# A change to a kernel

A Trainium2 kernel in raw Bass. Each change is traced through the code before it is run; then its result is given, and at the end why.

## The inputs

From the reference program:

~~~python
D_MODEL = 2048
BATCH = 1
SEQ = 512
DEPTH = 1
DEC_BATCH = 8
DEC_SEQ = 4
PAST_LEN = 2048
PAGE_SIZE = 128
EPS = 1e-6
D_RNN = D_MODEL // 2
LRU_BLOCKS = 16
LRU_BLOCK_W = D_RNN // LRU_BLOCKS
CONV_W = 4
LRU_C = 8.0
MLA_HEADS = 16
Q_LORA = D_MODEL // 4
KV_LORA = D_MODEL // 8
NOPE_DIM = 128
ROPE_DIM = 64
V_DIM = 128
ROPE_THETA = 10000.0
Q_BLOCK = 128
MEM_TOKENS = 256
MEM_HEADS = 4
MEM_HEAD_DIM = D_MODEL // 8
N_BRANCH = 3
PEER_HEADS = 8
PEER_KEYS = 128
PEER_EXPERTS = PEER_KEYS * PEER_KEYS
PEER_KEY_DIM = 128
PEER_TOPK = 16
PEER_BLOCK = 128
kernel_name = "hybrid_rglru_mla_mem_peer_step"
~~~

The reference program's inputs, by name, type and shape:

~~~text
x_prompt: float32 [1, 512, 2048]
x_sample: float32 [8, 4, 2048]
cache_mla_ckv: float32 [160, 128, 256]
cache_mla_krope: float32 [160, 128, 64]
cache_mem_k: float32 [8, 256, 4, 256]
cache_mem_v: float32 [8, 256, 4, 256]
state_lru_h: float32 [8, 1024]
state_lru_conv: float32 [8, 3, 1024]
page_table: int32 [8, 16]
mem_prompt: float32 [1, 256, 2048]
g_mix: float32 [2048]
w_in: float32 [2048, 10048]
conv_w: float32 [4, 1024]
conv_b: float32 [1024]
w_rec_a: float32 [16, 64, 64]
b_rec_a: float32 [1024]
w_rec_x: float32 [16, 64, 64]
b_rec_x: float32 [1024]
lru_lambda: float32 [1024]
w_o_lru: float32 [1024, 2048]
g_q_a: float32 [512]
w_q_b: float32 [512, 16, 192]
g_kv_a: float32 [256]
w_kv_b: float32 [256, 16, 256]
w_o_mla: float32 [2048, 2048]
g_mem: float32 [2048]
w_mem_k: float32 [2048, 4, 256]
w_mem_v: float32 [2048, 4, 256]
w_o_mem: float32 [1024, 2048]
w_out: float32 [2048, 2048]
g_ffn: float32 [2048]
w_peer_query: float32 [2048, 8, 2, 128]
peer_sub_keys: float32 [8, 2, 128, 128]
peer_u: float32 [16384, 2048]
peer_v: float32 [16384, 2048]
g_final: float32 [2048]
~~~

## The kernel

This version passes the check below. Parts that the changes do not touch are left out, as marked.

~~~python
from contextlib import ExitStack
import numpy as np
import concourse.bass as bass
from concourse import mybir
F32 = mybir.dt.float32
U32 = mybir.dt.uint32
I32 = mybir.dt.int32
ALU = mybir.AluOpType
ACT = mybir.ActivationFunctionType
AX = mybir.AxisListType
ds = bass.ds
P = 128
D = 2048
SETUP = 16 * 11
KD = D // P
SEQ = 512
NB = 8
NS = 4
SAMP = NB * NS
T = SEQ + SAMP
HALF = T // 2
NRNN = 8
MLA_H = 16
ROPE = 64
PAGES = 16
PAST = PAGES * P
MEM = 256
MEM_H = 4
PH = 8
TOPK = 16
EPS = 1e-6
MLA_SCALE = (128 + 64) ** -0.5
MEM_SCALE = 256 ** -0.5
GELU_A = 0.044715
GELU_S = 0.7978845608028654
SLOT = 2048
NROWS = 4
DENSE = 2
EXPERTS = 128 * 128
TILES = {3: 128, 4: 32, 2: 128, 0: 128, 1: 128}
A_TILES, B_TILES = (3, 4), (0, 1, 2)
A_LO, A_N, B_N = 3 * P, P + SAMP, 3 * P
PAIRS = (3, 4, 2, 0, 1)
JOBS = (("u", 3), ("u", 4), ("v", 3), ("v", 4), ("u", 2), ("v", 2), ("v", 0), ("v", 1))
FINAL = (3, 4, 2, 0, 1)
ELEMS = {2: (0, 128), 0: (128, 256)}
HELD = 72
NBUF = 4
RING = 5
TILE = 2048
GR, QM, QA, CKV, KROPE, XR, NPROJ = 0, 8, 16, 20, 22, 23, 31
HT = 0
PROJ = HT + KD * T
OMLA = PROJ + (NPROJ + 1) * T
RINGAT = OMLA + KD * T
SCR = RINGAT + RING * SLOT
NSCR = 7032
ARENA = SCR + NSCR
MN = OMLA
MEMK = MN + KD * MEM
MEMV = MEMK + 8 * MEM
PROJ_ORDER = [XR + c for c in range(8)] + [GR + c for c in range(8)] + [QA, QA + 1, QA + 2, QA + 3, CKV, CKV + 1, KROPE] + [QM + c for c in range(8)]
def proj_pair(n):
    return n % 3 if n < 16 else (n + 1) % 2
class Count:
    def __init__(self, sem):
        self.sem, self.base, self.k, self.i, self.per = sem, 0, 0, None, 0
    def value(self):
        n = self.base + self.k
        return n if self.i is None else self.i * self.per + n
    def up(self, eng, ins):
        self.k += 1
        ins.then_inc(self.sem, 1)
        eng.wait_ge(self.sem, self.value())
    def enter(self, i, per):
        self.base += self.k
        self.k, self.i, self.per = 0, i, per
    def leave(self, n):
        assert self.k == self.per, (self.sem, self.k, self.per)
        self.base += n * self.per
        self.k, self.i = 0, None
class Stream:
    def __init__(self):
        self.n, self.last, self.landed, self.plan = 0, {}, [0] * RING, {}
# ... lines 85 to 87 left out
        before = [self.landed[s] for s in slots]
# ... lines 89 to 113 left out
PLAN = plan_stream()
STAGES = (("mla_v", 2), ("merge_a", 80), ("out_a", 16), ("query_a", 16), ("merge_b", 80), ("out_b", 16), ("query_b", 16))
FIRST, WEIGHTS = {}, 0
# ... lines 117 to 119 left out
def merge_tile(M):
    if M < 16:
        return FIRST["merge_a"] + 5 * M
    return FIRST["merge_b"] + 5 * (M - 16)
def idx_count(t, r):
    return 4 * PAIRS.index(t) + r // 32 + 1
def build(nc, A, O):
    with ExitStack() as ctx:
        def sb(name, shape, dt=F32):
            return ctx.enter_context(nc.sbuf_tensor(name, shape, dt))
        def sem(name):
            return ctx.enter_context(nc.semaphore(name))
# ... lines 132 to 137 left out
        psum = ctx.enter_context(nc.psum_tensor("psum", [P, 8, 512], F32))
# ... lines 139 to 145 left out
        NVEC = pos
# ... lines 147 to 150 left out
        def v(name, j=0, n=None):
            o, m = at[name]
            return vec[:, o + j:o + j + (n or m - j)]
        def region(off, *shape):
            n = int(np.prod(shape))
            r = arena[:, off:off + n]
            if len(shape) == 2:
                return r.rearrange("p (a b) -> p a b", a=shape[0])
            if len(shape) == 3:
                return r.rearrange("p (a b c) -> p a b c", a=shape[0], b=shape[1])
            return r
        def halves(ap):
            return ap.rearrange("p (a b) -> p a b", a=2)
# ... lines 164 to 177 left out
        W = SEQ + NB * 5
        T1, T2, T3, RA, RU = (region(S0 + 2048 + 576 + n * W, W) for n in range(5))
        LOUT = S0 + 2048 + 576 + 5 * W
# ... lines 181 to 234 left out
        TK = SCR + 2304 + 2 * D
        idx_3, idx_4 = region(TK, P).bitcast(U32), region(TK + P, P).bitcast(U32)
        w_a = region(TK + 2 * P, 2, P)
        idx_s, w_s = region(TK + 4 * P, SAMP).bitcast(U32), region(TK + 4 * P + SAMP, SAMP)
        steps = region(TK + 4 * P + 2 * SAMP, TOPK)
        tsum_a = region(TK + 4 * P + 2 * SAMP + TOPK, 2 * PH)
        assert TK + 4 * P + 2 * SAMP + TOPK + 2 * PH <= SCR + NSCR
        acts_3, atmp_3 = ones[:, :], pages[:, :].bitcast(F32)
        acts_s, atmp_s, gather4 = newmask[:, 0:32], newmask[:, 32:64], newmask[:, 64:96]
        x1_b = region(0, 3, D)
        hf_b = region(PROJ, 3, D)
# ... lines 246 to 251 left out
        BK = PROJ + 3 * D
# ... lines 253 to 262 left out
        def kept_scores(t, u):
            n = 16 * t + u
            return kept[:, n, :] if n < 26 else kept_rest[:, n - 26, :]
        BX = 3 * D
# ... lines 267 to 277 left out
        IDX = {3: idx_3, 4: idx_4, 0: idx_b[:, 0, :], 1: idx_b[:, 1, :], 2: idx_b[:, 2, :]}
        WT = {3: w_a[:, 0, :], 4: w_a[:, 1, :], 0: w_b[:, 0, :], 1: w_b[:, 1, :], 2: w_b[:, 2, :]}
        FIN = {3: lone, 4: x1_s, 0: x1_b[:, 0, :], 1: x1_b[:, 1, :], 2: x1_b[:, 2, :]}
        products = nc.dram_tensor("products", (DENSE * P * EXPERTS, 1), F32, kind="Internal").ap()
        product_cols = products.rearrange("(t p e) o -> p t (e o)", t=DENSE, p=P)
        x1_park = nc.dram_tensor("x1_park", (A_N, D), F32, kind="Internal").ap()
        hf4_park = nc.dram_tensor("hf4_park", (SAMP, D), F32, kind="Internal").ap()
        stage_idx = sb("stage_idx", [P, 16], U32)
        def three(ap):
            return ap.rearrange("p (a n) -> p a n", a=3)
        def four(ap):
            return ap.rearrange("p (a n) -> p a n", a=4)
        def merge_view(M, ap):
            return ap if M < 16 else three(ap)
        def gate(M, j):
            if M < 16:
                return region(SCR + (3 * (M % 2) + j) * A_N, A_N)
            return (proj, hT)[M % 2][:, 3 * j:3 * j + 3, A_LO:SEQ]
        def merge_bank(M, k):
            return psum[:, 2 + 3 * (M % 2) + k, 0:A_N if M < 16 else B_N]
        def gate_bank(M, j):
            return psum[:, (3 * M + j) % 2, 0:A_N if M < 16 else B_N]
        def pair(n):
            return psum[:, 2 * n:2 * n + 2, 0:HALF]
        S = {}
        def s(name):
            if name not in S:
                S[name] = sem(name)
            return S[name]
# ... lines 307 to 310 left out
        def _(sp_):
# ... lines 312 to 314 left out
            def tile(name, j, i, src, n=TILE):
                g = PLAN[name]
                if i is None:
                    eng.wait_ge(ring_used, RING + g["free"][j])
                else:
                    eng.wait_ge(ring_used, i * g["per"] + (RING + g["base"] + j + 1 - g["per"] + g["slack"]))
                eng.dma_start(slots[g["slots"][j]][:, 0:n], src).then_inc(ring_landed[g["slots"][j]], 16)
# ... lines 322 to 335 left out
            def weights(stage, i, src):
                n = FIRST[stage] + i
                if n >= 4:
                    eng.wait_ge(s("w_used"), n - 3)
                eng.dma_start(w_slots[n % 4], src).then_inc(ring_landed[n % 4], 16)
# ... lines 341 to 361 left out
            eng.wait_ge(s("y_stored"), 80)
        first_row, c = {}, 0
        for job in JOBS:
            first_row[job] = c
            c += TILES[job[1]]
        V0 = first_row["v", 2]
        assert V0 % NBUF == 0
        V_ROWS = len(v_rows)
        def place(c):
            if c < V0:
                return rows[c % NBUF], s(f"row_landed{c % NBUF}"), 16 * (c // NBUF + 1)
            r = c - V0
            before = V0 // NBUF if r % V_ROWS < NBUF else 0
            return v_rows[r % V_ROWS], s(f"row_landed{r % V_ROWS}"), 16 * (before + r // V_ROWS + 1)
        @block.gpsimd
        def _(pool):
# ... lines 378 to 395 left out
            for table, t in JOBS:
                if (table, t) == ("u", 4):
                    pool.wait_ge(s("idx_ready"), idx_count(4, 127))
                    for q in range(4):
                        pool.dma_start(idx_s[32 * q:32 * q + 32], idx_4[0:SAMP, 32 * q:32 * q + 32]).then_inc(s("spread"), 16)
                    pool.wait_ge(s("spread"), 128)
                if (table, t) == ("v", 4):
                    pool.wait_ge(s("w_a_ready"), 1)
                    for q in range(4):
                        pool.dma_start(w_s[32 * q:32 * q + 32], w_a[0:SAMP, 1, 32 * q:32 * q + 32]).then_inc(s("spread"), 16)
                n = TILES[t]
                e0, e1 = ELEMS.get(t, (0, 0)) if table == "v" else (0, 0)
                asked = e0
                idx = idx_s if t == 4 else IDX[t]
                for r in range(n):
                    c = first_row[table, t] + r
                    row, landed, _n = place(c)
                    if table == "u" and t != 4 and r % 32 == 0:
# ... lines 414 to 426 left out
                    if (table, t, r) == ("u", 3, 3):
                        pool.wait_ge(s("parked"), 48)
                        for q in range(4):
                            pool.dma_start(lone_s[32 * q:32 * q + 32], hf4_park.rearrange("p (k n) -> p k n", k=KD)).then_inc(s("spread"), 16)
                    if (table, t, r) == ("u", 4, 3):
                        pool.wait_ge(s("rows_used"), first_row["u", 4])
                        pool.dma_start(lone, x1_park[0:P]).then_inc(s("sum3_landed"), 16)
                    if (table, t, r) == ("v", 2, HELD):
# ... lines 435 to 446 left out
        def _(pe):
            mm = nc.tensor.matmul
            def use(name, j, i=None):
                g = PLAN[name]
                n = g["before"][j] + g["step"][j]
                pe.wait_ge(ring_landed[g["slots"][j]], n if i is None else i * g["step"][j] + n)
                return slots[g["slots"][j]]
            def spin(bank, n, width=512):
                for _ in range(n):
                    mm(psum[:, bank, 512 - width:512], ones[:, :], hT[:, 0, 0:width], start=True, stop=True)
            def cols(out, w, rhs, start, stop):
                for a in range(2):
                    last = mm(out[:, a, :], w, rhs[:, a * HALF:(a + 1) * HALF], start=start, stop=stop)
                return last
            def square_sums(name, nk, out, sq, width):
                for k in range(nk):
                    pe.wait_ge(s(name + "_squared"), k + 1)
                    for a, o in enumerate(out):
                        last = mm(o, ones[:, :], sq(k)[:, a * width:(a + 1) * width], start=(k == 0), stop=(k == nk - 1))
                    last.then_inc(s(name + "_summed"), 1)
# ... lines 467 to 470 left out
            def project(n):
                w = use(f"proj{n}", 0)
                if n >= 3:
                    stored = n - 2 if n < 17 else n - 1
                    pe.wait_ge(s("proj_stored"), stored + RING)
                for k in range(KD):
                    last = cols(pair(proj_pair(n)), w[:, k * P:(k + 1) * P], hT[:, k, :], k == 0, k == KD - 1)
                last.then_inc(ring_used, 1)
            def mem_sums(lo, hi):
                for k in range(lo, hi):
                    pe.wait_ge(s("mem_squared"), k + 1)
                    mm(psum[:, 6, 0:MEM], ones[:, :], mem_sq[k % 8], start=(k == 0), stop=(k == KD - 1)).then_inc(s("mem_summed"), 1)
            def lru_gates(c):
                pe.wait_ge(s("conv_done"), c + 1)
                if c >= 1:
                    pe.wait_ge(s("gate_tanh"), 2 * c)
                cols(pair(2), bd[:, c, :], proj[:, XR + c, :], True, True)
                cols(pair(3), bd[:, 8 + c, :], proj[:, XR + c, :], True, True).then_inc(s("gates_ready"), 1)
# ... lines 489 to 659 left out
            def turn_out(b):
                pe.wait_ge(s("smla_scaled"), b + 1)
                for c in range(2):
                    last = nc.tensor.transpose(psum[:, 7, 256 + 64 * c:320 + 64 * c], ob[:, c * P:(c + 1) * P], ident[0:64, 0:64])
                last.then_inc(s("smla_out_turned"), 1)
# ... lines 665 to 682 left out
                def weigh_pages(g):
                    pe.wait_ge(s("smla_pT"), 5 * b + g + 1)
                    if g == 0 and b >= 1:
                        pe.wait_ge(s("smla_stored"), b)
                    for j in range(4):
                        pg = 4 * g + j
                        last = mm(psum[0:64, 7, 0:256], spT[:, pg, :], page_buf[:, pg, 384:640], start=(pg == 0), stop=False)
                    last.then_inc(s("past_used"), 1)
# ... lines 691 to 706 left out
            def weight(n):
                pe.wait_ge(ring_landed[n % 4], PLAN["end"]["landed"][n % 4] + 16 * (n // 4 + 1))
                return w_slots[n % 4]
# ... lines 710 to 719 left out
            def merge(M):
                lo, hi = (A_LO, T) if M < 16 else (0, A_LO)
                first = merge_tile(M)
                def prod(w, off, src, k0, n, out, signal):
                    for k in range(n):
                        last = mm(out, w[:, (off + k) * P:(off + k + 1) * P], src[:, k0 + k, lo:hi], start=(k == 0), stop=(k == n - 1))
                    last.then_inc(signal, 1)
                w = weight(first)
                if M >= 1:
                    pe.wait_ge(s("gate_done"), 3 * M - 1)
                prod(w, 0, hT, 0, KD, gate_bank(M, 0), s("w_used"))
                w = weight(first + 1)
                if M >= 1:
                    pe.wait_ge(s("gate_done"), 3 * M)
                prod(w, 0, hT, 0, KD, gate_bank(M, 1), s("w_used"))
                w = weight(first + 2)
                if M >= 2:
                    pe.wait_ge(s("merge_step"), 5 * (M - 1))
                if M == 17:
                    pe.wait_ge(s("qT_stored"), 16)
                if M == 16:
                    pe.wait_ge(s("ranked"), 16)
                    pe.wait_ge(s("scores_kept"), 16)
                prod(w, 0, proj, GR, 8, merge_bank(M, 0), s("lru_ready"))
                prod(w, 8, proj, QM, 8, merge_bank(M, 1), s("w_used"))
                w = weight(first + 3)
                pe.wait_ge(s("gate_done"), 3 * M + 1)
                prod(w, 0, hT, 0, KD, gate_bank(M, 2), s("w_used"))
                w = weight(first + 4)
                prod(w, 0, omla, 0, KD, merge_bank(M, 2), s("w_used"))
            for M in range(16):
                merge(M)
            pe.wait_ge(s("merge_step"), 80)
            for n in range(4):
                for q in range(4):
                    w = weight(FIRST["out_a"] + 4 * n + q).rearrange("p (k n) -> p k n", k=4)
                    for ti, t in enumerate(A_TILES):
                        r = TILES[t]
                        if q == 0 and n >= 2:
                            pe.wait_ge(s("x1_stored"), 2 * (n - 2) + ti + 1)
                        for k in range(4):
                            last = mm(psum[0:r, 4 + 2 * (n % 2) + ti, :], merged_a[:, 4 * q + k, ti * P:ti * P + r], w[:, k, :],
                                      start=(q == 0 and k == 0), stop=(q == 3 and k == 3))
                    last.then_inc(s("w_used"), 1)
            for ti, (t, hf) in enumerate(((3, lone), (4, hf_4))):
                r = TILES[t]
                pe.wait_ge(s("hf_done"), ti + 1)
                for g in range(4):
                    u = 4 * ti + g
                    if u >= 2:
                        pe.wait_ge(s("hfT_stored"), u - 1)
                    for j in range(4):
                        last = nc.tensor.transpose(psum[:, 5 + u % 2, j * P:j * P + r], hf[0:r, (4 * g + j) * P:(4 * g + j + 1) * P], ident[0:r, 0:r])
                    last.then_inc(s("hf_turned"), 1)
            pe.wait_ge(s("hfT_stored"), 8)
            pe.wait_ge(s("keys_landed"), 16)
            for u in range(17):
                if u < 16:
                    w = weight(FIRST["query_a"] + u)
                    if u >= 2:
                        pe.wait_ge(s("qT_stored"), u - 1)
                    for k in range(KD):
                        last = mm(psum[:, 5 + u % 2, 0:A_N], w[:, k * P:(k + 1) * P], hfT_a[:, k, :], start=(k == 0), stop=(k == KD - 1))
                    last.then_inc(s("w_used"), 1)
                if u >= 1:
                    q = u - 1
                    pe.wait_ge(s("qT_stored"), q + 1)
                    if q >= 2:
                        pe.wait_ge(s("ranked"), q - 1)
                        pe.wait_ge(s("scores_kept"), q - 1)
                    for ti, t in enumerate(A_TILES):
                        r = TILES[t]
                        last = mm(psum[0:r, ((7, 2), (3, 4))[ti][q % 2], 0:P], qT_a[:, q % 2, ti * P:ti * P + r], keysT_a[:, q, :], start=True, stop=True)
                    last.then_inc(s("scored"), 1)
            for M in range(16, 32):
                merge(M)
            pe.wait_ge(s("merge_step"), 160)
            for n in range(4):
                for q in range(4):
                    w = weight(FIRST["out_b"] + 4 * n + q).rearrange("p (k n) -> p k n", k=4)
                    for t in B_TILES:
                        if q == 0 and n >= 2:
                            pe.wait_ge(s("x1_stored"), 8 + 3 * (n - 2) + t + 1)
                        for k in range(4):
                            last = mm(psum[:, 3 * (n % 2) + t, :], merged_b[:, 4 * q + k, t * P:(t + 1) * P], w[:, k, :],
                                      start=(q == 0 and k == 0), stop=(q == 3 and k == 3))
                    last.then_inc(s("w_used"), 1)
            pe.wait_ge(s("x1_stored"), 8 + 12)
            for t in B_TILES:
                pe.wait_ge(s("hf_done"), 2 + t + 1)
                for g in range(4):
                    u = 4 * t + g
                    if u >= 4:
                        pe.wait_ge(s("hfT_stored"), 8 + u - 3)
                    for j in range(4):
                        last = nc.tensor.transpose(psum[:, u % 4, j * P:(j + 1) * P], hf_b[:, t, (4 * g + j) * P:(4 * g + j + 1) * P], ident)
                    last.then_inc(s("hf_turned"), 1)
            pe.wait_ge(s("hfT_stored"), 8 + 12)
            pe.wait_ge(s("keys_landed"), 32)
            for u in range(17):
                if u < 16:
                    w = weight(FIRST["query_b"] + u)
                    if u >= 2:
                        pe.wait_ge(s("qT_stored"), 16 + u - 1)
                    for k in range(KD):
                        last = mm(psum[:, u % 2, 0:B_N], w[:, k * P:(k + 1) * P], hfT_b[:, k, :], start=(k == 0), stop=(k == KD - 1))
                    last.then_inc(s("w_used"), 1)
                if u >= 1:
                    q = u - 1
                    pe.wait_ge(s("qT_stored"), 16 + q + 1)
                    if q >= 2:
                        pe.wait_ge(s("ranked"), 16 + q - 1)
                        pe.wait_ge(s("scores_kept"), 16 + 2 * (q - 1))
                    for t in B_TILES:
                        last = mm(psum[:, (4 if t < 2 else 2) + q % 2, t * P:(t + 1) * P], qT_b[:, q % 2, t * P:(t + 1) * P], keysT_b[:, q, :], start=True, stop=True)
                    last.then_inc(s("scored"), 1)
            U_LANDED = [PLAN["end"]["landed"][j] + 16 * len(range(j, WEIGHTS, 4)) for j in range(4)]
            for n in range(256):
                b, k0 = n // 8, 2 * (n % 8)
                pe.wait_ge(ring_landed[n % 4], U_LANDED[n % 4] + 16 * (n // 4 + 1))
                for t in range(DENSE):
# ... lines 841 to 854 left out
        def _(act):
# ... lines 856 to 868 left out
            def squares(name, nk, src, width, landed=None):
                for k in range(nk):
                    if landed:
                        landed(k)
                    if k >= 2:
                        act.wait_ge(s(name + "_summed"), k - 1)
                    a_((T1, T2)[k % 2][:, 0:width], src(k), ACT.Square).then_inc(s(name + "_squared"), 1)
            def root(name, r):
                act.wait_ge(s(name + "_inv"), 1)
                a_(r, r, ACT.Sqrt).then_inc(s(name + "_rms"), 1)
# ... lines 879 to 885 left out
            def mem_squares(lo, hi):
                for k in range(lo, hi):
                    if k >= 8:
                        act.wait_ge(s("mem_summed"), k - 7)
                    a_(mem_sq[k % 8], mn[:, k, :], ACT.Square).then_inc(s("mem_squared"), 1)
            def conv_input(c):
                act.wait_ge(s("proj_stored"), c + 1 + RING)
                if c >= 1:
                    act.wait_ge(s("conv_done"), c)
                else:
                    act.wait_ge(s("xp_zeroed"), 1)
                a_(xp[:, 3:], proj[:, XR + c, 0:SEQ], ACT.Copy).then_inc(s("xp_copied"), 1)
# ... lines 898 to 957 left out
            def exp(out, in_, bias, scale, total, signal):
                return a_(out, in_, ACT.Exp, bias=bias, scale=scale, accum_out=total).then_inc(signal, 1)
# ... lines 960 to 1030 left out
            def gates(M):
                for j, after in enumerate((1, 2, 4)):
                    act.wait_ge(s("w_used"), merge_tile(M) + after)
                    if j == 0 and M >= 2:
                        act.wait_ge(s("merge_step"), 5 * (M - 1))
                    a_(gate(M, j), merge_view(M, gate_bank(M, j)), ACT.Tanh, scale=0.5).then_inc(s("gate_done"), 1)
            def square(name, t, out, src):
                a_(out, src, ACT.Square, accum_out=v("e", t, 1)[0:TILES[t]]).then_inc(s(name + "_squared"), 1)
            def norm_root(name, t, turn):
                act.wait_ge(s(name + "_inv"), turn + 1)
                r = v("s", t, 1)[0:TILES[t]]
                a_(r, r, ACT.Sqrt).then_inc(s(name + "_rms"), 1)
            for M in range(16):
                gates(M)
            act.wait_ge(s("w_used"), FIRST["out_a"])
            act.dma_start(keysT_a, A["keysT"]).then_inc(s("keys_landed"), 16)
            act.wait_ge(s("x1_stored"), 7)
            square("ffn", 3, lone, x1_3)
            act.wait_ge(s("x1_stored"), 8)
            square("ffn", 4, hf_4[0:SAMP], x1_4[0:SAMP])
            norm_root("ffn", 3, 0)
            norm_root("ffn", 4, 1)
            act.dma_start(x1_park[0:P], x1_3).then_inc(s("parked"), 16)
            act.dma_start(x1_park[P:A_N], x1_4[0:SAMP]).then_inc(s("parked"), 16)
            act.wait_ge(s("hf_done"), 2)
            act.dma_start(hf4_park, hf_4[0:SAMP]).then_inc(s("parked"), 16)
            for u in range(8):
                g, lo, r = u % 4, (u // 4) * P, (P, SAMP)[u // 4]
                act.wait_ge(s("hf_turned"), u + 1)
                a_(hfT_a[:, 4 * g:4 * g + 4, lo:lo + r], four(psum[:, 5 + u % 2, :])[:, :, 0:r], ACT.Copy).then_inc(s("hfT_stored"), 1)
            act.wait_ge(s("parked"), 48)
            for u in range(17):
                if u < 16:
                    act.wait_ge(s("w_used"), FIRST["query_a"] + u + 1)
                    if u >= 2:
                        act.wait_ge(s("scored"), u - 1)
                    a_(qT_a[:, u % 2, :], psum[:, 5 + u % 2, 0:A_N], ACT.Copy).then_inc(s("qT_stored"), 1)
                if u >= 1:
                    act.wait_ge(s("scored"), u)
                    a_(scores_s[0:SAMP, u - 1, :], psum[0:SAMP, (3, 4)[(u - 1) % 2], 0:P], ACT.Copy).then_inc(s("scores_kept"), 1)
            def gelu_tanh(turn, x):
                act.wait_ge(s("gelu_in"), turn + 1)
                a_(x, x, ACT.Tanh, scale=GELU_S).then_inc(s("gelu_tanh"), 1)
            for M in range(16, 32):
                gates(M)
                if M == 24:
                    act.wait_ge(s("top_shifted"), 1)
                    a_(w_a, w_a, ACT.Exp).then_inc(s("top_exp"), 1)
                if M == 25:
                    gelu_tanh(0, atmp_3)
                if M == 28:
                    gelu_tanh(1, atmp_s)
            act.wait_ge(s("w_used"), FIRST["out_b"])
            act.wait_ge(s("merge_step"), 160)
            for t in B_TILES:
                act.dma_start(x1_b[:, t, :], A["x_tok"][t * P:(t + 1) * P, :]).then_inc(s("x_tok_landed"), 16)
            act.dma_start(gain_b, A["g_ffn"].broadcast_to([P, D])).then_inc(s("gain_landed"), 16)
            act.dma_start(keysT_b, A["keysT"]).then_inc(s("keys_landed"), 16)
            for t in B_TILES:
                act.wait_ge(s("x1_stored"), 8 + 10 + t)
                square("ffn", t, hf_b[:, t, :], x1_b[:, t, :])
            for t in B_TILES:
                norm_root("ffn", t, 2 + t)
            for u in range(12):
                t, g = u // 4, u % 4
                act.wait_ge(s("hf_turned"), 8 + u + 1)
                a_(hfT_b[:, 4 * g:4 * g + 4, t * P:(t + 1) * P], four(psum[:, u % 4, :]), ACT.Copy).then_inc(s("hfT_stored"), 1)
            act.dma_start(x1_s[0:SAMP], x1_park[P:A_N]).then_inc(s("x_tok_landed"), 16)
            for u in range(17):
                if u < 16:
                    act.wait_ge(s("w_used"), FIRST["query_b"] + u + 1)
                    if u >= 2:
                        act.wait_ge(s("scored"), 16 + u - 1)
                    a_(qT_b[:, u % 2, :], psum[:, u % 2, 0:B_N], ACT.Copy).then_inc(s("qT_stored"), 1)
                if u >= 1:
                    act.wait_ge(s("scored"), 16 + u)
                    for t in range(2):
                        a_(kept_scores(t, u - 1), psum[:, 4 + (u - 1) % 2, t * P:(t + 1) * P], ACT.Copy).then_inc(s("scores_kept"), 1)
            act.dma_start(gain_f, A["g_final"].broadcast_to([P, D])).then_inc(s("gain_landed"), 16)
            for b in range(32):
                g = b % 2
                act.wait_ge(s("w_used"), WEIGHTS + 8 * b + 8)
                if b >= 2:
                    act.wait_ge(s(f"products_stored{g}"), 16 * (b // 2))
                for t in range(DENSE):
                    a_(product_buf[:, g, t, :], psum[:, 4 + DENSE * g + t, :], ACT.Copy).then_inc(s("products_copied"), 1)
                act.wait_ge(s("products_copied"), DENSE * (b + 1))
                act.dma_start(product_cols[:, :, 512 * b:512 * b + 512], product_buf[:, g]).then_inc(s(f"products_stored{g}"), 16)
                if b == 17:
                    act.wait_ge(s("top_shifted"), 2)
                    a_(w_b, w_b, ACT.Exp).then_inc(s("top_exp"), 1)
                if b == 21:
# ... lines 1123 to 1136 left out
        def _(dve):
            V = nc.vector
            own = Count(s("dve_step"))
            def do(ins):
                own.up(dve, ins)
# ... lines 1142 to 1147 left out
            def norm(name, sums, r, nk, nf, x, gain):
                dve.wait_ge(s(name + "_summed"), nk)
                do(V.tensor_scalar(r, sums, 1.0 / nf, EPS, ALU.mult, ALU.add))
                V.reciprocal(r, r).then_inc(s(name + "_inv"), 1)
                dve.wait_ge(s(name + "_rms"), 1)
                for k in range(nk):
                    V.scalar_tensor_tensor(x(k), x(k), v(gain, k, 1), r, ALU.mult, ALU.mult).then_inc(s(name + "_normed"), 1)
# ... lines 1155 to 1167 left out
            def keep_proj(n):
                dve.wait_ge(ring_used, n + 1 + RING)
                V.tensor_tensor(halves(proj[:, PROJ_ORDER[n], :]), pair(proj_pair(n)), halves(x_scale), ALU.mult).then_inc(s("proj_stored"), 1)
# ... lines 1171 to 1262 left out
            def neg_max(scores, nm, scale, signal):
                do(V.tensor_reduce(nm, scores, AX.X, ALU.max, negate=True))
                V.tensor_scalar(nm, nm, scale, None, ALU.mult).then_inc(signal, 1)
            def normalise(p, rc, total, signal):
                do(V.reciprocal(rc, total))
                V.tensor_scalar(p, p, rc, None, ALU.mult).then_inc(signal, 1)
# ... lines 1269 to 1290 left out
            PER = 2 * (1 + 16)
# ... lines 1292 to 1326 left out
            def queries(b):
                q = qs2[b % 2]
                for c in range(2):
                    do(V.tensor_copy(q[:, c, :], qabs[:, c, b, :]))
                V.tensor_copy(q[0:ROPE, 2, :], qpe[:, b, :]).then_inc(s("qs_ready"), 1)
            def keep_out(b):
                dve.wait_ge(s("smla_out_turned"), b + 1)
                o = os_.rearrange("p c (h b q) -> p c h b q", h=MLA_H, b=NB)
                do(V.tensor_copy(o[:, 0, :, b, :], psum[:, 7, 256:320].rearrange("p (h q) -> p h q", h=MLA_H)))
                V.tensor_copy(o[:, 1, :, b, :], psum[:, 7, 320:384].rearrange("p (h q) -> p h q", h=MLA_H)).then_inc(s("smla_stored"), 1)
            queries(0)
            for b in range(NB):
# ... lines 1339 to 1341 left out
                for half in range(2):
                    dve.wait_ge(s("past_scored"), 3 * b + 2 + half)
                    do(V.tensor_reduce(v("nm", 2 * half, 1)[0:64], psum[0:64, 2 * half:2 * half + 2, :], AX.XY, ALU.max, negate=True))
                do(V.tensor_tensor(v("nm", 0, 1)[0:64], v("nm", 0, 1)[0:64], v("nm", 2, 1)[0:64], ALU.min))
                V.tensor_scalar(v("nm", 0, 1)[0:64], v("nm", 0, 1)[0:64], v("nm", 1, 1)[0:64], MLA_SCALE, ALU.min, ALU.mult).then_inc(s("smla_max"), 1)
                if b + 1 < NB:
                    queries(b + 1)
# ... lines 1349 to 1357 left out
            V.tensor_copy(omla[:, :, SEQ:T], psum[:, 0, :].rearrange("p (h t) -> p h t", h=MLA_H)).then_inc(s("omla_done"), 1)
            ms = s("merge_step")
            def products_in(M):
                g0, g1 = gate(M, 0), gate(M, 1)
                dve.wait_ge(s("gate_done"), 3 * M + 1)
                dve.wait_ge(s("lru_ready"), M + 1)
                V.scalar_tensor_tensor(g0, g0, 1.0, merge_view(M, merge_bank(M, 0)), ALU.add, ALU.mult).then_inc(ms, 1)
                dve.wait_ge(s("gate_done"), 3 * M + 2)
                dve.wait_ge(s("w_used"), merge_tile(M) + 3)
                V.scalar_tensor_tensor(g1, g1, 1.0, merge_view(M, merge_bank(M, 1)), ALU.add, ALU.mult).then_inc(ms, 1)
                dve.wait_ge(ms, 5 * M + 2)
                V.tensor_tensor(g0, g0, g1, ALU.add).then_inc(ms, 1)
            def merge_out(M):
                g0, g2 = gate(M, 0), gate(M, 2)
                out = merged_a[:, M, :] if M < 16 else three(merged_b[:, M - 16, :])
                dve.wait_ge(s("gate_done"), 3 * M + 3)
                dve.wait_ge(s("w_used"), merge_tile(M) + 5)
                V.scalar_tensor_tensor(g2, g2, 1.0, merge_view(M, merge_bank(M, 2)), ALU.add, ALU.mult).then_inc(ms, 1)
                dve.wait_ge(ms, 5 * M + 4)
                V.tensor_tensor(out, g0, g2, ALU.add).then_inc(ms, 1)
# ... lines 1378 to 1386 left out
            def norm_scale(name, t, turn):
                r = v("s", t, 1)[0:TILES[t]]
                dve.wait_ge(s(name + "_squared"), turn + 1)
                do(V.tensor_scalar(r, v("e", t, 1)[0:TILES[t]], 1.0 / D, EPS, ALU.mult, ALU.add))
                V.reciprocal(r, r).then_inc(s(name + "_inv"), 1)
            def norm_rows(name, t, turn, out, src, gain, signal):
                n = TILES[t]
                dve.wait_ge(s(name + "_rms"), turn + 1)
                V.scalar_tensor_tensor(out, src, v("s", t, 1)[0:n], gain, ALU.mult, ALU.mult).then_inc(s(signal), 1)
# ... lines 1396 to 1401 left out
            def best16(scores, top, where, spare):
                dve.sem_inc(s("turn"), 1)
                do(V.max(top[:, 0:8], scores))
                dve.sem_inc(s("turn"), 1)
                do(V.max_index(where[:, 0:8], top[:, 0:8], scores))
                dve.sem_inc(s("turn"), 1)
                do(V.match_replace(spare, top[:, 0:8], scores, low))
                dve.sem_inc(s("turn"), 1)
                do(V.max(top[:, 8:16], spare))
                dve.sem_inc(s("turn"), 1)
                do(V.max_index(where[:, 8:16], top[:, 8:16], spare))
# ... lines 1413 to 1419 left out
            def rank_samples(lo, hi):
                for u in range(lo, hi):
                    dve.wait_ge(s("scores_kept"), u + 1)
                    best16(scores_s[0:SAMP, u, :], v16_a[0:SAMP, u, 16:32], is_a[0:SAMP, 1, :], sc2_s[0:SAMP])
                    do(V.tensor_copy(i16_a[0:SAMP, u, 16:32], is_a[0:SAMP, 1, :]))
# ... lines 1425 to 1451 left out
            def pairs_a(t, h0):
                ti = A_TILES.index(t)
                pairs(t, h0, v16_a[:, :, 16 * ti:16 * ti + 16], i16_a[:, :, 16 * ti:16 * ti + 16], cand_a, eq_a, small_a)
            def pairs_b(t, h0):
                pairs(t, h0, v16_b[:, t], i16_b[:, t], cand_b, eq_b, small_b)
            def shift_tops(w, tsum):
                wv = w.rearrange("p t (h k) -> p (t h) k", k=TOPK)
                do(V.tensor_copy(tsum, wv[:, :, 0:1].squeeze(2)))
                V.tensor_tensor(wv, wv, tsum.unsqueeze(2).broadcast_to([P, tsum.shape[1], TOPK]), ALU.subtract).then_inc(s("top_shifted"), 1)
            def share_tops(w, tsum, turn, signal):
                wv = w.rearrange("p t (h k) -> p (t h) k", k=TOPK)
                dve.wait_ge(s("top_exp"), turn + 1)
                do(V.tensor_reduce(tsum, wv, AX.X, ALU.add))
                do(V.reciprocal(tsum, tsum))
                V.tensor_tensor(wv, wv, tsum.unsqueeze(2).broadcast_to([P, tsum.shape[1], TOPK]), ALU.mult).then_inc(signal, 1)
            def gelu_in(x, src):
                do(V.scalar_tensor_tensor(x, src, GELU_A, src, ALU.mult, ALU.mult))
                V.scalar_tensor_tensor(x, x, 1.0, src, ALU.add, ALU.mult).then_inc(s("gelu_in"), 1)
            def gelu_out(turn, x, src, w):
                dve.wait_ge(s("gelu_tanh"), turn + 1)
                do(V.scalar_tensor_tensor(x, x, 1.0, src, ALU.add, ALU.mult))
                do(V.scalar_tensor_tensor(x, x, 0.5, w, ALU.mult, ALU.mult))
            def u_row(c, h, out):
                row, landed, n = place(c)
                dve.wait_ge(landed, n)
                V.tensor_tensor_reduce(row, row, h, 1.0, 0.0, ALU.mult, ALU.add, out).then_inc(s("rows_used"), 1)
            taken = 0
            def take(n):
                nonlocal taken
                for c in range(taken, taken + n):
                    if c < first_row["u", 4]:
                        u_row(c, lone, acts_3[:, c:c + 1])
                    elif c < first_row["v", 3]:
                        r = c - first_row["u", 4]
                        row, landed, k = place(c)
                        dve.wait_ge(s("spread"), 64)
                        dve.wait_ge(landed, k)
                        row = row.rearrange("p (k n) -> p k n", k=KD)
                        V.tensor_tensor_reduce(row, row, lone_s, 1.0, 0.0, ALU.mult, ALU.add, acts_s[:, r:r + 1]).then_inc(s("rows_used"), 1)
                    elif c >= first_row["v", 4]:
                        r = c - first_row["v", 4]
                        row, landed, k = place(c)
                        dve.wait_ge(landed, k)
                        w = atmp_s[:, r:r + 1]
                        if r == 0:
                            dve.sem_inc(s("x1_done"), 1)
                            ins = V.tensor_scalar(acc_s, row, w, None, ALU.mult)
                        else:
                            ins = V.scalar_tensor_tensor(acc_s, row, w, acc_s, ALU.mult, ALU.add)
                        ins.then_inc(s("rows_used"), 1)
                        dve.wait_ge(s("rows_used"), c + 1)
                    else:
                        r = c - first_row["v", 3]
                        if r == 0:
                            dve.wait_ge(s("sum3_landed"), 16)
                        row, landed, k = place(c)
                        dve.wait_ge(landed, k)
                        V.scalar_tensor_tensor(lone, row, atmp_3[:, r:r + 1], lone, ALU.mult, ALU.add).then_inc(s("rows_used"), 1)
                        dve.wait_ge(s("rows_used"), c + 1)
                taken += n
            dve.wait_ge(s("parked"), 48)
            pairs_a(3, 0)
            pairs_a(3, 2)
            take(4)
            pairs_a(3, 4)
            take(4)
            pairs_a(3, 6)
            take(4)
            products_in(16)
            merge_out(16)
            rank_samples(0, 6)
            take(5)
            products_in(17)
            take(10)
            for M in range(18, 32):
                if M == 25:
                    share_tops(w_a, tsum_a, 0, s("w_a_ready"))
                    dve.wait_ge(s("rows_used"), first_row["u", 4])
                    gelu_in(atmp_3, acts_3)
                if M == 26:
                    dve.wait_ge(s("w_a_ready"), 1)
                    gelu_out(0, atmp_3, acts_3, WT[3])
                if M == 27:
                    dve.wait_ge(s("rows_used"), first_row["v", 3])
                    gelu_in(atmp_s, acts_s)
                take(4)
                merge_out(M - 1)
                if M in (18, 19):
                    rank_samples(5 * M - 84, 5 * M - 79)
                if 20 <= M < 24:
                    pairs_a(4, 2 * (M - 20))
                if M == 23:
                    shift_tops(w_a, tsum_a)
                take(7)
                products_in(M)
                if M < 31:
                    take(4)
            merge_out(31)
            take(4)
            dve.wait_ge(s("x_tok_landed"), 32 + 48)
            for n in range(4):
                dve.wait_ge(s("w_used"), FIRST["out_b"] + 4 * n + 4)
                for t in B_TILES:
                    x = x1_b[:, t, n * 512:(n + 1) * 512]
                    V.scalar_tensor_tensor(x, psum[:, 3 * (n % 2) + t, :], 0.5, x, ALU.mult, ALU.add).then_inc(s("x1_stored"), 1)
                if n < 3:
                    take(16)
            for t in B_TILES:
                norm_scale("ffn", t, 2 + t)
            dve.wait_ge(s("gain_landed"), 32)
            for t in B_TILES:
                norm_rows("ffn", t, 2 + t, hf_b[:, t, :], x1_b[:, t, :], gain_b, "hf_done")
            dve.wait_ge(s("hf_done"), 5)
            take(3)
            dve.wait_ge(s("spread"), 64 + 64 + 64)
            gelu_out(1, atmp_s, acts_s, w_s)
            dve.wait_ge(s("hfT_stored"), 8 + 12)
            def rank_b(t, u, scores):
                best16(scores, v16_b[:, t, u, :], is_b[:, t, :], sc2_b)
                return V.tensor_copy(i16_b[:, t, u, :], is_b[:, t, :])
            for u in range(16):
                dve.wait_ge(s("scored"), 16 + u + 1)
                rank_b(2, u, psum[:, 2 + u % 2, 2 * P:3 * P]).then_inc(s("ranked"), 1)
                dve.wait_ge(s("ranked"), 16 + u + 1)
                take(2)
            assert taken == first_row["u", 2]
            dve.sem_inc(s("x1_done"), 1)
            pairs_b(2, 0)
            dve.wait_ge(s("qT_stored"), 16 + 16)
            do(V.tensor_copy(acc[0], four(hf_b[:, 2, :])))
            dve.wait_ge(s("scores_kept"), 16 + 32)
            for r in range(P):
                row, landed, n = place(first_row["u", 2] + r)
                dve.wait_ge(landed, n)
                V.tensor_tensor_reduce(four(row), four(row), acc[0], 1.0, 0.0, ALU.mult, ALU.add, acts_2[:, r:r + 1]).then_inc(s("rows_used"), 1)
                if r in (3, 7, 11):
                    pairs_b(2, (r + 1) // 2)
                if 12 <= r < 52 and r % 5 == 0:
                    for n in range(4 * (r // 5 - 3), 4 * (r // 5 - 3) + 4):
                        do(rank_b(n // 16, n % 16, kept_scores(n // 16, n % 16)))
                if 52 <= r < 92 and r % 5 == 0:
                    pairs_b((r // 5 - 11) // 4, 2 * ((r // 5 - 11) % 4))
                if r == 92:
                    shift_tops(w_b, tsum_b)
            dve.wait_ge(s("rows_used"), V0)
            gelu_in(atmp_b[:, 2, :], acts_2)
            share_tops(w_b, tsum_b, 1, s("w_b_ready"))
            dve.wait_ge(s("w_b_ready"), 1)
            gelu_out(2, atmp_b[:, 2, :], acts_2, WT[2])
            dve.wait_ge(s("gain_landed"), 48)
            for job, t in enumerate((2, 0, 1)):
                a = acc[job % 2]
                if t < DENSE:
                    x, src = atmp_b[:, t, :], dense_acts[:, t * P:(t + 1) * P]
                    dve.wait_ge(s(f"elems_landed{t}"), 16 * 128)
                    gelu_in(x, src)
                    gelu_out(3 + t, x, src, WT[t])
                for r in range(P):
                    c = first_row["v", t] + r
                    row, landed, n = place(c)
                    dve.wait_ge(landed, n)
                    V.scalar_tensor_tensor(a, four(row), atmp_b[:, t, r:r + 1], a if r else four(x1_b[:, t, :]), ALU.mult, ALU.add).then_inc(s("rows_used"), 1)
                    dve.wait_ge(s("rows_used"), c + 1)
                    if job == 0:
                        if r == 84:
                            norm_scale("fin", 3, 0)
# ... lines 1618 to 1637 left out
def layouts(np, inp):
    f = {k: np.asarray(a) for k, a in inp.items()}
    def blocks(w):
        k, n = w.shape[0] // P, w.shape[1] // P
        return np.ascontiguousarray(w.reshape(k, P, n, P).transpose(2, 1, 0, 3).reshape(n, P, k * P))
    def feat(x):
        return np.ascontiguousarray(x.T.reshape(-1, P, x.shape[0]).transpose(1, 0, 2))
# ... lines 1645 to 1648 left out
    A = {"x_cols": feat(x_tok)}
    A["w_proj"] = blocks(np.concatenate([gr, qm, qa, ckv, kr, kr, xr], 1))
    A["w_mem_k"] = blocks(f["w_mem_k"].reshape(D, 1024))
    def moving(w, n):
        return np.ascontiguousarray(w.reshape(4, 4, P, n, 512).transpose(3, 0, 2, 1, 4).reshape(4 * n, P, 2048))
# ... lines 1654 to 1692 left out
    def col(a):
        return a.reshape(-1, P).T
# ... lines 1695 to 1707 left out
    where = np.concatenate([np.arange(SEQ), PAST + np.tile(np.arange(NS), NB)]).astype(np.float32)
# ... lines 1709 to 1713 left out
    A["steps"] = np.tile(np.arange(TOPK, dtype=np.float32), (P, 1))
    return A
N_POOL = 160
OUTS = {"y_tok": (T, D), "ckv": (P, 2, T), "krope": (ROPE, T), "memk": (P, 8, MEM), "memv": (P, 2, 1024),
        "h_last": (P, 8, NB + 1), "conv_last": (P, 8, (NB + 1) * 3)}
def kernel(**inputs):
# ... lines 1720 to 1723 left out
    A = {k: nc.dram_tensor("in_" + k, a.shape, mybir.dt.from_np(a.dtype), kind="ExternalInput").ap() for k, a in arrays.items()}
    O = {k: nc.dram_tensor("out_" + k, shape, F32, kind="ExternalOutput").ap() for k, shape in OUTS.items()}
# ... lines 1726 to 1728 left out
    def tok(a):
        return np.ascontiguousarray(a.transpose(2, 1, 0).reshape(a.shape[2], -1))
# ... lines 1731 to 1738 left out
~~~

## The check

Each version is built for the chip and then run in the instruction-level simulator with its race detector on. The run must end, and the outputs must be finite and agree with the reference within bounds. A version can fail by a data race, a semaphore race, a deadlock, NaN or inf, wrong values, a read of memory that it has not written, or a refusal by the build. The simulator fills memory that was never written with NaN and refuses most reads of bytes that still belong to an earlier tile. The race detector takes semaphore waits and drains, with what follows from them, as order. Queue order serves between TensorE's matmuls and transposes, except in the row-tile case below; on another engine it does not order a compute instruction's write after an earlier compute instruction's read, whatever the distance. It also counts as data races, when nothing orders them, two engines on one PSUM bank and 32-partition quadrant, reads included; two matmuls from different row tiles of one tiling mode into one bank and quadrant; and two Pool instructions in which different Q7 cores both read or both write the same 16 partitions, the cores being counted from each operand's start partition. A wait on an engine's compute instruction covers its earlier compute instructions. Most reads of SBUF or PSUM bytes last written under another tensor's name are refused, padding included.

## Change 1, to the kernel above

~~~diff
--- before.py
+++ after.py
@@ -793,9 +793,11 @@
                     last.then_inc(s("scored"), 1)
             for M in range(16, 32):
                 merge(M)
-            pe.wait_ge(s("merge_step"), 160)
+            pe.wait_ge(s("gate_done"), 96)
             for n in range(4):
                 for q in range(4):
+                    if n == 0:
+                        pe.wait_ge(s("merge_step"), 80 + 20 * (q + 1))
                     w = weight(FIRST["out_b"] + 4 * n + q).rearrange("p (k n) -> p k n", k=4)
                     for t in B_TILES:
                         if q == 0 and n >= 2:
@@ -1076,9 +1078,9 @@
                 if M == 24:
                     act.wait_ge(s("top_shifted"), 1)
                     a_(w_a, w_a, ACT.Exp).then_inc(s("top_exp"), 1)
-                if M == 25:
+                if M == 26:
                     gelu_tanh(0, atmp_3)
-                if M == 28:
+                if M == 29:
                     gelu_tanh(1, atmp_s)
             act.wait_ge(s("w_used"), FIRST["out_b"])
             act.wait_ge(s("merge_step"), 160)
@@ -1526,12 +1528,13 @@
             for M in range(18, 32):
                 if M == 25:
                     share_tops(w_a, tsum_a, 0, s("w_a_ready"))
+                if M == 26:
                     dve.wait_ge(s("rows_used"), first_row["u", 4])
                     gelu_in(atmp_3, acts_3)
-                if M == 26:
+                if M == 27:
                     dve.wait_ge(s("w_a_ready"), 1)
                     gelu_out(0, atmp_3, acts_3, WT[3])
-                if M == 27:
+                if M == 28:
                     dve.wait_ge(s("rows_used"), first_row["v", 3])
                     gelu_in(atmp_s, acts_s)
                 take(4)
@@ -1542,7 +1545,7 @@
                     pairs_a(4, 2 * (M - 20))
                 if M == 23:
                     shift_tops(w_a, tsum_a)
-                take(7)
+                take(4 if M == 31 else 6)
                 products_in(M)
                 if M < 31:
                     take(4)
@@ -1555,14 +1558,14 @@
                     x = x1_b[:, t, n * 512:(n + 1) * 512]
                     V.scalar_tensor_tensor(x, psum[:, 3 * (n % 2) + t, :], 0.5, x, ALU.mult, ALU.add).then_inc(s("x1_stored"), 1)
                 if n < 3:
-                    take(16)
+                    take((15, 15, 8)[n])
             for t in B_TILES:
                 norm_scale("ffn", t, 2 + t)
             dve.wait_ge(s("gain_landed"), 32)
             for t in B_TILES:
                 norm_rows("ffn", t, 2 + t, hf_b[:, t, :], x1_b[:, t, :], gain_b, "hf_done")
             dve.wait_ge(s("hf_done"), 5)
-            take(3)
+            take(5)
             dve.wait_ge(s("spread"), 64 + 64 + 64)
             gelu_out(1, atmp_s, acts_s, w_s)
             dve.wait_ge(s("hfT_stored"), 8 + 12)
@@ -1573,7 +1576,7 @@
                 dve.wait_ge(s("scored"), 16 + u + 1)
                 rank_b(2, u, psum[:, 2 + u % 2, 2 * P:3 * P]).then_inc(s("ranked"), 1)
                 dve.wait_ge(s("ranked"), 16 + u + 1)
-                take(2)
+                take(min(4 if u % 2 else 3, first_row["u", 2] - taken))
             assert taken == first_row["u", 2]
             dve.sem_inc(s("x1_done"), 1)
             pairs_b(2, 0)
~~~

### Trace

1. The hunks in order.
 - PE, out_b: the wait `merge_step >= 160` becomes `gate_done >= 96`, plus `merge_step >= 80 + 20*(q+1)` at n == 0. It touches merged_b and PSUM banks 0 to 5.
 - ACT: gelu_tanh(0) moves from M 25 to 26, and gelu_tanh(1) from 28 to 29.
 - DVE: gelu_in(atmp_3) moves to M 26, gelu_out(0) to 27, and gelu_in(atmp_s) to 28.
 - DVE loop: take(7) becomes take(6), or 4 at M == 31.
 - DVE out_b: take(16) three times becomes 15, 15, 8. Then take(3) becomes take(5).
 - DVE ranking loop: take(2) becomes 3 or 4, capped by what remains.

2. merged_b under the split wait. Each M adds five to merge_step, the last one on the add that writes `merged_b[:, M - 16, :]`. For q = 0 the matmuls read rows 0..3, i.e. M 16..19, complete at 5*20 = 100, and the wait asks for 80 + 20 = 100. For q = 1 it is M 20..23 and 120. For q = 3 it is M 28..31 and 160. For n >= 1 the 160 has already been waited. The operand reads are covered.

3. Are the output banks free at n = 0? The output is `psum[:, 3 * (n % 2) + t, :]`, so n = 0 writes banks 0, 1 and 2, and all three are written at q = 0. Banks 0 and 1 are gate banks, `(3 * M + j) % 2`, read only by ACT in gates(M). 32 tiles times 3 gives gate_done 96, so those reads are finished.

4. Bank 2 is different. `merge_bank(M, k)` is 2 + 3*(M%2) + k: even M uses 2, 3, 4 and odd M uses 5, 6, 7. The last user of bank 2 is M = 30, k = 0, read by DVE in products_in(30), whose first increment takes merge_step to 151. At q = 0 PE has asked only for 100.

5. Does another wait order that read before PE?
 - PE merge(31) waits `merge_step >= 5*(31 - 1)` = 150. That is reached by merge_out(29), which DVE issues in iteration M = 30 before take(6) and products_in(30).
 - ACT gates(31), j = 0, waits merge_step 150 as well, and j = 1, 2 wait only w_used. So gate_done 96 carries nothing past 150.
 - PE's `gate_done` waits inside merge(31), 92, 93 and 94, lead to ACT and not to the DVE read.
 - weight(...) waits on landed DMAs; the printed `weights` waits on w_used, which PE itself increments. Lines 341 to 361, which call it, are left out and are not guessed at.
 On the printed lines PE may start bank 2 of out_b while DVE has yet to read merge_bank(30, 0). The removed wait of 160 was the edge. This is a write against a read of the same bytes, and also two engines on one bank and quadrant. The Trainium skill's PSUM page says that hardware does not arbitrate such a pair and that the bank must be guarded by a semaphore.

6. Banks 3 and 4 (M = 30, k = 1, 2) and bank 5 (M = 31, k = 0) are written at n = 1, after the q = 3 wait of 160. Those close. Bank 2 alone stays open.

7. Row counts. The jobs start at u3 0, u4 128, v3 160, v4 288, u2 320. Before the loop 4+4+4+5+10 = 27. M 18 to 30 add 14 each: 13*14 = 182, giving 209. M = 31 adds 4+4, giving 217. After merge_out(31): 221. The out_b takes add 38: 259. take(5): 264. The ranking loop adds 8*(3+4) = 56: 320, which meets `assert taken == first_row["u", 2]`.

8. The moved GELU steps. At M = 26 taken is 27 + 8*14 = 139, so `rows_used >= 128` can be met; at M = 25 it would be 125, which explains the move. gelu_out(0) comes at M = 27 with taken 153, before the first v3 row, 160, uses atmp_3. At M = 28 taken is 167, so the wait for 160 is met by rows already issued.

9. Does ACT meet DVE in a cycle? gates(26) needs merge_step 125, given by merge_out(24) in DVE iteration 25. gelu_in 1 comes at the top of iteration 26, and gelu_out(0) waits for the tanh at 27. gates(29) needs 140, from merge_out(27) in iteration 28, after gelu_in 2. No cycle arises. WT[3] keeps its `w_a_ready` wait.

10. The wait `spread >= 64 + 64 + 64` before gelu_out(1). The printed increments are lone_s (64), idx_s (64) and w_s (64); the last is issued by Pool at the start of job ("v", 4), after every v3 row up to 287. Formerly DVE had taken 288 rows there; now it has taken 264. Row 268 goes to `rows[c % NBUF]`, slot 0, which row 264 holds unread. The exact Pool wait lies in lines 414 to 426, left out. If it protects the four slots, Pool stops near row 268 and spread stays at 128. DVE waits for 192 before it takes any further row, so both stop. If it did not, the slots would be overwritten unread. A second fault, hence a hang.

11. Order of the two. The bank 2 pair comes at the start of out_b, while DVE is still between M = 30 and 31. The spread wait comes after out_b and the norm. The bank 2 pair lacks an edge whatever the timing, so a detector that works from waits meets it in any schedule. If it were only timing dependent, the hang would be what shows.

12. Forecast: failure by a data race on PSUM bank 2, PE's out_b n = 0, q = 0, t = 2 write against DVE's products_in(30) read. The starved `spread` wait at 264 rows stands behind it as a hang.

Verdict before the run: it fails with a data race (chance of passing: 3 in 100).

### Result

The version failed with a data race.

~~~text
PsumBankConflict: PSUM bank conflict (core 0): PE WRITE(psum) and the earlier DVE READ(psum) both use PSUM bank 2, partitions 0-31, and nothing orders them: the earlier instruction is DVE instruction #1885 and engine PE is only synchronized with DVE instructions through #1878.
Prior Instruction I-19388 : DVE TensorScalarPtr wait:S[lru_ready]>=31 out=[dt.float32@arena_set+9088:[[52088, 128], [544, 3], [1, 128]]] in=[dt.float32@arena_set+9088:[[52088, 128], [544, 3], [1, 128]], 1, dt.float32@psum_set+1024:[[4096, 128], [1, 384]]] op0=AluOpType.add reverse0=False op1=AluOpType.mult reverse1=False apply_transpose=False is_tensor_scalar_addr=False is_scalar_tensor_tensor=True is_tensor_tensor_scan=False negate_second_output=False  update:S[merge_step]++1
Current Instruction I-12492 :  PE Matmult out=[dt.float32@psum_set+1024:[[4096, 128], [1, 512]]] in=[dt.float32@arena_set+38912:[[52088, 128], [1, 512]], dt.float32@arena_set+17664:[[52088, 128], [1, 128]]] start_tensor_calc=True stop_tensor_calc=False tile_size=(128, 128) tile_position=(0, 0) 
~~~

## Trying a fix

Steps 4 and 5 found it: the DVE read of `psum_set+1024` is `products_in(30)`, I-19388, waiting `lru_ready` 31, whose increment makes `merge_step` 151; PE's bank-2 matmul asks only 100. Step 10's `spread` wait at 264 rows is likely the same slip and is mended too.

~~~diff
--- before.py
+++ after.py
@@ -795,4 +795,5 @@
                 merge(M)
             pe.wait_ge(s("gate_done"), 96)
+            pe.wait_ge(s("merge_step"), 151)
             for n in range(4):
                 for q in range(4):
@@ -1567,6 +1568,4 @@
             dve.wait_ge(s("hf_done"), 5)
             take(5)
-            dve.wait_ge(s("spread"), 64 + 64 + 64)
-            gelu_out(1, atmp_s, acts_s, w_s)
             dve.wait_ge(s("hfT_stored"), 8 + 12)
             def rank_b(t, u, scores):
@@ -1577,4 +1576,7 @@
                 rank_b(2, u, psum[:, 2 + u % 2, 2 * P:3 * P]).then_inc(s("ranked"), 1)
                 dve.wait_ge(s("ranked"), 16 + u + 1)
+                if u == 7:
+                    dve.wait_ge(s("spread"), 64 + 64 + 64)
+                    gelu_out(1, atmp_s, acts_s, w_s)
                 take(min(4 if u % 2 else 3, first_row["u", 2] - taken))
             assert taken == first_row["u", 2]
~~~

The wait for 151 covers the last read of bank 2 and still leaves `merge_out(30)` and M 31 to the q = 3 wait. Ranking takes bring 264 to 288 after u = 6, so at u = 7 every v3 row is taken, Pool can send `w_s`, and `atmp_s` is ready before row 288. The risk is a left-out buffer that shares bytes with `w_s` or `acts_s` during ranking, or a left-out wait that the later v3 rows starve. Passing is likely. Chance of passing: 80 in 100.

The patched version passed the check.

The run confirms that both edits together pass; neither was tested alone, and nothing was run on a chip. The bank 2 fault is cured by an edge. "asks only 100" holds for the q = 0 wait alone: PE had already waited for 150 in `merge(31)`. The 151 also holds back t = 0 and 1, whose banks did not need it; 100, 120 and 140 were redundant already, behind the 150. The `spread` wait is not "the same slip": bank 2 lacked an order, while that wait, if step 10 is right, could never be met. Moving the `spread` wait rests on Pool's left-out lines, as the try's "likely" says.

## Why change 1 failed

Two engines on one PSUM bank and quadrant need an order, reads included; the check states it and the PSUM page agrees. Before the change `pe.wait_ge(s("merge_step"), 160)` gave it. PE's strongest remaining wait on DVE, 150, is met by `merge_out(29)`, ahead of `take(6)` and the read.

A chip could be harmed (not run): with DVE late, PE overwrites unread sums, and an overlap in time raises `PSUM_COLLISION`.

The trace in hindsight. Steps 4 and 5 decided it. Step 11's "while DVE is still between M = 30 and 31" is a guess at timing that the message does not settle: it shows only that in this run the read in `products_in(30)` came before PE's write. The missing order is settled.

The row counts recount correctly: 27, 209, 221, 259, 264, 320. Step 10's hang rested on the left-out Pool wait and was never reached, so it stays not run. The patched version avoids its premise: the 192 wait and `gelu_out(1, ...)` now stand at u == 7, where 264 + 3*4 + 3*4 = 288 rows have been taken and the first ("v", 4) row is still to come.

To carry over. When one full wait before a matmul phase is split by operand readiness, list for each PSUM bank the phase writes the last access by another engine and the count it signals; the waits, directly or through what follows from them, must order that access before the bank's first write, as well as cover the operands.
